# A change to a kernel

A Trainium2 kernel in Tile for eight cores. Each change is traced through the code before it is run; then its result is given, and at the end why.

## The inputs

From the reference program:

~~~python
D_MODEL = 2048
BATCH = 1
SEQ = 256
DEPTH = 1
CHUNK = 64
Q_BLOCK = 128
N_MEM = 256
EPS = 1e-6
ROPE_THETA = 500000.0
FOX_HEADS = 8
FOX_DIM = 128
FOX_W = FOX_HEADS * FOX_DIM
DIFF_HEADS = 4
DIFF_QK_DIM = 64
DIFF_V_DIM = 2 * DIFF_QK_DIM
DIFF_QK_W = DIFF_HEADS * 2 * DIFF_QK_DIM
DIFF_V_W = DIFF_HEADS * DIFF_V_DIM
ROPE_DIM = DIFF_QK_DIM // 4
MEM_HEADS = 4
MEM_DIM = 128
MEM_W = MEM_HEADS * MEM_DIM
D_FF = 5632
IN_SIZES = (FOX_W, FOX_W, FOX_W, FOX_HEADS, DIFF_QK_W, DIFF_QK_W, DIFF_V_W, MEM_W)
D_IN = sum(IN_SIZES)
kernel_name = 'hybrid_gated_fox_diffattn_macaron_block'
_drawn_inputs = setup_float32
def setup_float32(seed: int = 0) -> dict:
    key = jax.random.key(0)
    ks = iter(jax.random.split(key, 48))
    L = DEPTH
    def nrm(shape, fan_in):
        return jax.random.normal(next(ks), shape, jnp.float32) * fan_in ** -0.5
    def gain(n):
        return 1.0 + 0.05 * jax.random.normal(next(ks), (L, n), jnp.float32)
    return {
        'x': jax.random.normal(next(ks), (BATCH, SEQ, D_MODEL), jnp.float32),
        'mem': jax.random.normal(next(ks), (BATCH, N_MEM, D_MODEL), jnp.float32),
        'ffn1_pre_g': gain(D_MODEL),
        'ffn1_w_gate': nrm((L, D_MODEL, D_FF), D_MODEL),
        'ffn1_w_up': nrm((L, D_MODEL, D_FF), D_MODEL),
        'ffn1_w_down': nrm((L, D_FF, D_MODEL), D_FF),
        'ffn1_post_g': gain(D_MODEL),
        'mix_pre_g': gain(D_MODEL),
        'w_in': nrm((L, D_MODEL, D_IN), D_MODEL),
        'fox_f_bias': jax.random.uniform(next(ks), (L, FOX_HEADS), jnp.float32, 1.0, 4.0),
        'diff_lambda_q1': 0.1 * jax.random.normal(next(ks), (L, DIFF_QK_DIM), jnp.float32),
        'diff_lambda_k1': 0.1 * jax.random.normal(next(ks), (L, DIFF_QK_DIM), jnp.float32),
        'diff_lambda_q2': 0.1 * jax.random.normal(next(ks), (L, DIFF_QK_DIM), jnp.float32),
        'diff_lambda_k2': 0.1 * jax.random.normal(next(ks), (L, DIFF_QK_DIM), jnp.float32),
        'diff_head_g': gain(DIFF_V_DIM),
        'mem_norm_g': gain(D_MODEL),
        'w_mem_kv': nrm((L, D_MODEL, 2 * MEM_W), D_MODEL),
        'w_branch_fox': nrm((L, FOX_W, D_MODEL), FOX_W),
        'w_branch_diff': nrm((L, DIFF_V_W, D_MODEL), DIFF_V_W),
        'w_branch_mem': nrm((L, MEM_W, D_MODEL), MEM_W),
        'w_merge_gate': nrm((L, D_MODEL, 3 * D_MODEL), D_MODEL),
        'b_merge_gate': 0.02 * jax.random.normal(next(ks), (L, 3 * D_MODEL), jnp.float32),
        'w_out': nrm((L, D_MODEL, D_MODEL), D_MODEL),
        'mix_post_g': gain(D_MODEL),
        'ffn2_pre_g': gain(D_MODEL),
        'ffn2_w_gate': nrm((L, D_MODEL, D_FF), D_MODEL),
        'ffn2_w_up': nrm((L, D_MODEL, D_FF), D_MODEL),
        'ffn2_w_down': nrm((L, D_FF, D_MODEL), D_FF),
        'ffn2_post_g': gain(D_MODEL),
    }
def setup_float32(seed=0):
    import zlib
    import numpy as np
    out = dict(_drawn_inputs(seed))
    spreads = {}
    factors = {'diff_lambda_q1': 200.0,
     'mem_norm_g': 8.0,
     'b_merge_gate': 8.0,
     'ffn2_post_g': 3.466,
     'diff_lambda_q2': 64.0,
     'diff_lambda_k2': 64.0,
     'diff_head_g': 8.0,
     'fox_f_bias': 3.739}
    for name, (base, spread) in spreads.items():
        noise = np.random.default_rng([zlib.crc32(name.encode()), seed]).standard_normal(out[name].shape)
        drawn = base * np.exp(spread * noise) if base else spread * noise
        out[name] = __import__('jax').numpy.asarray(drawn.astype(out[name].dtype))
    for name, factor in factors.items():
        out[name] = (out[name] * factor).astype(out[name].dtype)
    return out
def setup_inputs():
    return {k: jnp.asarray(v).astype(jnp.bfloat16) for k, v in setup_float32(0).items()}
~~~

## The kernel

This version passes the check below. Parts that the changes do not touch are left out, as marked.

~~~python
import numpy as np
import ml_dtypes
from concourse import mybir
import concourse.bass as bass
BF = mybir.dt.bfloat16
F32 = mybir.dt.float32
AF = mybir.ActivationFunctionType
ALU = mybir.AluOpType
AX = mybir.AxisListType
CORES = ("core_a", "core_b", "hbm")
GROUPS = [list(range(8))]
EPS = 1e-6
NEG = -1e30
P = 128
J = 16
FL = 704
def input_shard_spec():
    col = (None, None, CORES)
    row = (None, CORES, None)
    return {
        "ffn1_w_gate": col,
        "ffn1_w_up": col,
# ... lines 23 to 32 left out
def _tables():
# ... lines 34 to 54 left out
    for r in range(8):
        cs[r, :, 0] = 1.0
        if r < 4:
# ... lines 58 to 63 left out
            um[r, :, 2] = NEG
        else:
            for blk in (0, 64):
                for off in (0, 8):
# ... lines 68 to 81 left out
class Interleaver:
    def __init__(self, free_banks):
        self.t = 0.0
        self.events = {}
        self.tasks = []
        self.free_banks = free_banks
        self.clock = {"act": 0.0, "dve": 0.0}
        self.chain = 0.0
    def op(self, engine, ns):
        end = max(self.clock[engine], self.chain) + ns
        self.clock[engine] = end
        self.chain = end + 60.0
    def add(self, gen, prio, ready=0.0):
        self.tasks.append([gen, ready, None, prio])
    def fire(self, name, delay=0.0):
        self.events[name] = max(self.t, self.chain) + delay
    def run(self):
        for e in self.clock:
            self.clock[e] = 0.0
        while self.tasks:
            best = None
            for task in self.tasks:
                gen, ready, cond, prio = task
                if cond is not None:
                    if cond[0] == "ev":
                        if cond[1] not in self.events:
                            continue
                        ready = max(ready, self.events[cond[1]])
                    elif len(self.free_banks) < cond[1]:
                        continue
                key = (0, prio) if ready <= self.t else (1, ready)
                if best is None or key < best[0]:
                    best = (key, ready, task)
            assert best is not None, "no task can run"
            _, ready, task = best
            self.t = max(self.t, ready)
# ... lines 118 to 133 left out
            elif kind == "prio":
                task[3] = val
            else:
                task[1] = self.t
                task[2] = (kind, val)
def _cols(*aps):
    sizes = [int(np.prod(a.shape[1:])) for a in aps if hasattr(a, "shape")]
    return max(sizes, default=0)
class Counted:
    def __init__(self, engine, il):
        self.engine, self.il = engine, il
    def __getattr__(self, name):
        call = getattr(self.engine, name)
        def counted(*args, **kw):
            n = _cols(*args)
            if n:
                fast = name == "tensor_copy" and all(a.dtype == BF for a in args)
                self.il.op("dve", 70.0 + (0.27 if fast else 1.04) * n)
            return call(*args, **kw)
        return counted
def kernel(tc, ins, outs):
    engines = {mybir.EngineType.PE, mybir.EngineType.Activation, mybir.EngineType.DVE, mybir.EngineType.SP}
    with tc.sbuf_pool(name="sb", bufs=1) as pool, tc.psum_pool(name="ps", bufs=1) as pp:
        with tc.sbuf_pool(name="wp", bufs=1) as wp:
            with tc.manual_schedule(engines=engines):
                _body(tc, ins, outs, pool, pp, wp)
def _body(tc, ins, outs, pool, pp, wp):
    nc = tc.nc
    out = outs[0]
    tabs = {k: nc.inline_tensor(v, name=f"tab_{k}") for k, v in _tables().items()}
    sp = nc.sync
    gq = nc.gpsimd
    mm = nc.tensor.matmul
    COL = 0.515
    free_banks = list(range(8))
    il = Interleaver(free_banks)
    held = {}
    def bank(shape, name, dt=F32):
        assert free_banks, "no free PSUM bank for " + name
        i = free_banks.pop(0)
        cnt[0] += 1
        t = pp.tile(shape, dt, name=f"{name}_{cnt[0]}", tag=f"b{i}")
        held[id(t)] = (i, t)
        return t
    def free(t):
        free_banks.append(held.pop(id(t))[0])
    cnt = [0]
    def sb(shape, dt, name, tag=None, bufs=None):
        cnt[0] += 1
        n = f"{name}_{cnt[0]}"
        return pool.tile(shape, dt, name=n, tag=tag or n, bufs=bufs)
    def big(name, tag):
        return sb([P, 4096], BF, name, tag=tag)
    def mid(shape, name):
        return sb(shape, BF, name, tag="mid", bufs=3)
    def wt(shape, dt, name, offset):
        cnt[0] += 1
        return wp.tile(shape, dt, name=f"{name}_{cnt[0]}", offset=offset)
    YB = 8 * 4 * FL * 2
    DB = 2 * YB
    table = [None]
    def need(name):
        if table[0] != name:
            nc.scalar.preload_act_table_set(name)
            il.op("act", 1280.0)
            table[0] = name
    NLE, SILU = "natural_log_exp_and_others", "silu_and_others"
    def act(dst, src, func, **kw):
        if func in (AF.Exp, AF.Ln):
            need(NLE)
        elif func == AF.Silu:
            need(SILU)
        il.op("act", 90.0 + 0.85 * _cols(src))
        return nc.scalar.activation(dst, src, func, **kw)
    V = Counted(nc.vector, il)
    loads = []
    DEPTH = 4
    def load(dst, src, depth=None):
        d = sp.dma_start(out=dst, in_=src)
        loads.append(d)
        if depth and len(loads) > depth:
            tc.add_manual_dep(
                d.ins,
                loads[-1 - depth].ins.name,
                mybir.DependencyInfo(mybir.DependencyClass.Sync, mybir.DependencyReason.DATA),
                reason="short queue ahead of the exchanges",
            )
        return d
    xt = big("x", "bigA")
    xv = xt[:].rearrange("p (h f) -> p h f", h=2)
    xsrc = ins["x"][0].rearrange("(h p) f -> p h f", h=2)
    def load_x(c):
        load(xv[:, :, c * 512 : c * 512 + 512], xsrc[:, :, c * 512 : c * 512 + 512])
    load_x(0)
    cbt = sb([P, 656], BF, "cb")
    grow = sb([P, P], BF, "grow")
    grow1 = sb([16, P], BF, "grow1")
    nc.scalar.dma_start(out=grow1[:], in_=ins["ffn1_pre_g"][:, :].rearrange("o (j p) -> (o j) p", p=P))
    nc.scalar.dma_start(out=cbt[:], in_=tabs["cb"][:, :])
    need(NLE)
    warm = sb([P, 512], BF, "warm", tag="xch", bufs=4)
    V.memset(warm[:], 0.0)
    epst = sb([P, 1], F32, "eps")
    V.memset(epst[:], EPS)
    mean2048 = sb([P, P], BF, "mean2048")
    V.memset(mean2048[:], 1.0 / 2048)
    mean128 = sb([P, P], BF, "mean128")
    V.memset(mean128[:], 1.0 / 128)
    onesf = sb([P, P], F32, "onesf")
    V.memset(onesf[:], 1.0)
    gains = ["ffn1_post_g", "mix_pre_g", "mix_post_g", "ffn2_pre_g"]
    for i, g in enumerate(gains):
        gq.dma_start(out=grow[i * 16 : i * 16 + 16, :], in_=ins[g][:, :].rearrange("o (j p) -> (o j) p", p=P))
    gq.dma_start(out=grow[70:71, :], in_=ins["diff_head_g"][:, :])
    gpid = gq.partition_id()
    bm = ins["b_merge_gate"][0, :].rearrange("(i r m p) -> i r m p", i=3, r=8, m=2)
    for i in range(3):
        gq.dma_start(out=grow[64 + 2 * i : 66 + 2 * i, :], in_=bm[i, bass.ds(gpid, 1), :, :].rearrange("a m p -> (a m) p"))
    scal = sb([P, 24], F32, "scal")
    gq.dma_start(out=scal[:], in_=tabs["scal"][bass.ds(gpid * P, P), :])
    xo = wt([32, 2048], BF, "xo", YB + 28928)
    for h in range(2):
        gq.dma_start(out=xo[h * 16 : h * 16 + 16, :], in_=ins["x"][0, bass.ds(gpid * 16 + h * 128, 16), :])
    sil = sb([P, 2, 6, P], BF, "sil")
    gmem_b = sb([P, 16], BF, "gmemb")
    gq.dma_start(out=gmem_b[:], in_=ins["mem_norm_g"][0, :].rearrange("(p j) -> p j", j=16))
    fb8 = sb([P, 8], BF, "fb8")
    gq.dma_start(out=fb8[:], in_=ins["fox_f_bias"][0:1, :].to_broadcast([P, 8]))
    lamv = sb([1, 4, 64], BF, "lamv")
    for i, n in enumerate(["diff_lambda_q1", "diff_lambda_k1", "diff_lambda_q2", "diff_lambda_k2"]):
        gq.dma_start(out=lamv[:, i, :], in_=ins[n][:, :])
    def load_gu(wg, wu, base, order, tiles, depth=None, before=None):
        gv = ins[wg][0].rearrange("(j p) f -> p j f", p=P)
        uv = ins[wu][0].rearrange("(j p) f -> p j f", p=P)
        for c in order:
            if before:
                before(c)
            t = wt([P, 2, 2 * FL], BF, f"{wg}{c}", base + c * 8 * FL)
            for q in (0, 1) if c == 0 or depth else (slice(0, 2),):
                load(t[:, q, 0:FL], gv[:, 2 * c : 2 * c + 2, :][:, q, :], depth)
                load(t[:, q, FL:], uv[:, 2 * c : 2 * c + 2, :][:, q, :], depth)
            tiles[c] = t
    def load_down(wn, tiles, depth=None):
        for n in range(4):
            t = wt([P, 6, 512], BF, f"{wn}{n}", DB + n * 6144)
            cols = slice(n * 512, n * 512 + 512)
            load(t[64:128, 0, :], ins[wn][0, 0:64, cols], depth)
            wv = ins[wn][0, 64:704, cols].rearrange("(u p) f -> p u f", p=P)
            for u in (0, 2, 4) if depth else (0,):
                n_u = min(2, 5 - u) if depth else 5
                load(t[:, 1 + u : 1 + u + n_u, :], wv[:, u : u + n_u, :], depth)
            tiles[n] = t
    gu1, wd1 = [None] * 8, [None] * 4
    memh = []
    def before_gu1(c):
        if c in (2, 4, 5):
            load_x({2: 1, 4: 2, 5: 3}[c])
        if c == 5:
            for h in range(2):
                t = wt([P, 2048], BF, "mem", YB + 33024 + h * 4096)
                load(t[:], ins["mem"][0, h * 128 : h * 128 + 128, :])
                memh.append(t[:])
    load_gu("ffn1_w_gate", "ffn1_w_up", 0, range(8), gu1, before=before_gu1)
    wkv = wt([P, J, P], BF, "wkv", YB + 24832)
    load(wkv[:], ins["w_mem_kv"][0].rearrange("(p j) f -> p j f", j=J))
    load_down("ffn1_w_down", wd1)
    pid = sp.partition_id()
    two = sp.snap(pid >= 4)
    base = sp.snap(pid * 128 + ((pid >= 1) + (pid >= 2) + (pid >= 3)) * 128)
    win = wt([P, J, 6 * P + 8], BF, "win", YB)
    wiv = ins["w_in"][0].rearrange("(j p) f -> p j f", p=P)
    def load_win(slot, n, off):
        for j in range(0, 16, 4):
            load(win[:, j : j + 4, slot * P : slot * P + n], wiv[:, j : j + 4, bass.ds(off, n)], DEPTH)
    load_win(0, P, base + two * 2184)
    load_win(2, 256, base + two * 1672 + 1024)
    load_win(4, 256, base + two * 1160 + 2048)
    load(win[:, :, 6 * P : 6 * P + 8], wiv[:, :, 3072:3080], DEPTH)
    load_win(1, P, base + two * 3592 + 128)
    cst = sb([P, 2, 256], F32, "cs")
    load(cst[:], tabs["cs"][bass.ds(pid * P, P), :].rearrange("p (a t) -> p a t", a=2), DEPTH)
    umt = sb([P, 3, P], BF, "um")
    load(umt[:], tabs["um"][bass.ds(pid * P, P), :].rearrange("p (a t) -> p a t", a=3), DEPTH)
    wgv = ins["w_merge_gate"][0].rearrange("(j p) (i f) -> p j i f", p=P, i=3)
    wgate = []
    for i in range(3):
        t = wt([P, J, 256], BF, f"wgate{i}", i * 8192)
        for j in range(0, 16, 4):
            load(t[:, j : j + 4, :], wgv[:, j : j + 4, i, bass.ds(pid * 256, 256)], DEPTH)
        wgate.append(t)
    wbr = wt([P, 16, 256], BF, "wbr", 24576)
    wfv = ins["w_branch_fox"][0].rearrange("(k p) f -> p k f", p=P)
    load(wbr[:, 0:4, :], wfv[:, 0:4, :], DEPTH)
    load(wbr[:, 4:8, :], wfv[:, 4:8, :], DEPTH)
    load(wbr[:, 8:12, :], ins["w_branch_diff"][0].rearrange("(k p) f -> p k f", p=P), DEPTH)
    load(wbr[:, 12:16, :], ins["w_branch_mem"][0].rearrange("(k p) f -> p k f", p=P), DEPTH)
    wo = wt([P, 2, 2048], BF, "wo", 32768)
    for k in range(2):
        for n in (0, 1024):
            load(wo[:, k, n : n + 1024], ins["w_out"][0, k * P : k * P + P, n : n + 1024], DEPTH)
    selc = wt([P, 8, P], BF, "selc", 40960)
    gfin_b = wt([P, 256], BF, "gfinb", 43008)
    gsrc = ins["ffn2_post_g"][0, :].rearrange("(c d) -> c d", c=8)
    load(gfin_b[:], gsrc.unsqueeze(0).to_broadcast([16, 8, 256]), DEPTH)
    gu2, wd2 = [None] * 8, [None] * 4
    ident, rotm, ones, sel = cbt[:, 0:128], cbt[:, 128:256], cbt[:, 256:384], cbt[:, 384:400]
    upper = sb([P, P], F32, "upper")
    identf = sb([P, P], F32, "identf")
    same_t = sb([P, P], F32, "samet")
    nc.gpsimd.tensor_copy(upper[:], cbt[:, 400:528])
    nc.gpsimd.tensor_copy(same_t[:], cbt[:, 528:656])
    nc.gpsimd.tensor_copy(identf[:], ident)
    upper, identf, same_t = upper[:], identf[:], same_t[:]
    wps = bank([P, 512], "warm")
    for _ in range(6):
        mm(wps[:], lhsT=warm[:, 0:128], rhs=warm[:], start=True, stop=True)
    free(wps)
    def rstd_into(dst, src):
        act(dst, src, AF.Ln, bias=epst[:])
        act(dst, dst, AF.Exp, scale=-0.5)
    def rstd_dve(dst, src):
        i32 = mybir.dt.int32
        n = dst.shape[1]
        v, t = sb([P, n], F32, "nv", tag="nv"), sb([P, n], F32, "nt", tag="nt")
        hb_ = sb([P, n], i32, "nh", tag="nh")
        V.tensor_scalar(v[:], src, EPS, None, op0=ALU.add)
        V.tensor_scalar(hb_[:], v[:].bitcast(i32), 1, None, op0=ALU.logical_shift_right)
        V.tensor_scalar(dst.bitcast(i32), hb_[:], -1, 0x5F3759DF, op0=ALU.mult, op1=ALU.add)
        for _ in range(2):
            V.scalar_tensor_tensor(t[:], dst, -0.5, dst, op0=ALU.mult, op1=ALU.mult)
            V.tensor_tensor(t[:], t[:], v[:], op=ALU.mult)
            V.scalar_tensor_tensor(dst, t[:], 1.5, dst, op0=ALU.add, op1=ALU.mult)
    def transpose_step(src, diags, gain, dst, j2, blk):
        ps = bank([P, 2, 256], "tp")
        for q in range(2):
            for h in range(2):
                mm(ps[:, q, h * 128 : h * 128 + 128], lhsT=blk(src[h], j2 * 2 + q), rhs=diags[h][:, 0:P], start=True, stop=True)
        for q in range(2):
            j = j2 * 2 + q
            if q == 0:
                act(dst[:, j, :], ps[:, q, :], AF.Copy, scale=gain[:, j : j + 1])
            else:
                V.tensor_scalar(dst[:, j, :], ps[:, q, :], gain[:, j : j + 1], None, op0=ALU.mult)
        free(ps)
    def gu_lhs(gu, j, m):
        w = gu[j // 2][:, j % 2, :]
        o = 640 if m == 10 else (m % 2) * 768 + (m // 2) * P
        return w[:, o : o + P]
    h1 = big("h1", "bigB")
    h1v = h1[:].rearrange("p (j t) -> p j t", j=J)
    gps = bank([P, 1024], "gps", BF)
    nc.tensor.transpose(gps[:, 0:16], grow1[:], ident[0:16, 0:16])
    g1T = sb([P, 16], F32, "g1T")
    V.tensor_copy(g1T[:], gps[:, 0:16])
    free(gps)
    xs_ = [xv[:, 0, :], xv[:, 1, :]]
    idents = [cbt, cbt]
    ag_s = sb([P, 1], F32, "ags")
    fbs = sb([P, 8], F32, "fbs")
    xss = sb([P, 2, 4], F32, "xss")
    xjk = mid([P, 2048], "xjunk")
    rbc = sb([P, 256], F32, "rbc", tag="yg", bufs=1)
    def x_step(j2):
        transpose_step(xs_, idents, g1T, h1v, j2, lambda s, j: s[:, j * P : j * P + P])
        if j2 % 2 == 1:
            c = j2 // 2
            cols = slice(c * 512, c * 512 + 512)
            act(xjk[:, 0:512], xs_[0][:, cols], AF.Square, accum_out=xss[:, 0, c : c + 1])
            V.scalar_tensor_tensor(xjk[:, 1024:1536], xs_[1][:, cols], 1.0, xs_[1][:, cols], op0=ALU.mult, op1=ALU.mult, accum_out=xss[:, 1, c : c + 1])
    def scale_diag(sums, dg):
        xr = sb([P, 2], F32, "xrs")
        V.tensor_reduce(xr[:], sums[:], axis=AX.X, op=ALU.add)
        V.tensor_scalar(xr[:], xr[:], 1.0 / 2048, None, op0=ALU.mult)
        rstd_into(xr[:], xr[:])
        for h in range(2):
            V.tensor_scalar(dg[:, h, :], ident, xr[:, h : h + 1], None, op0=ALU.mult)
    def scale_bcast(dst, dg):
        yield "banks", 1
        rps = bank([P, 2, P], "rbc")
        for h in range(2):
            mm(rps[:, h, :], lhsT=onesf[:], rhs=dg[:, h, :], start=True, stop=True)
        act(dst, rps[:].rearrange("p h t -> p (h t)"), AF.Copy)
        free(rps)
        yield "pe", 500
    def transpose_gains():
        gps = bank([P, 1024], "gps", BF)
        nc.tensor.transpose(gps[:, 0:71], grow[0:71, :], ident[0:71, 0:71])
        V.tensor_copy(gT[:], gps[:, 0:71])
        free(gps)
        V.scalar_tensor_tensor(ag_s[:], hg, scal[:, 4:5], scal[:, 3:4], op0=ALU.mult, op1=ALU.add)
        V.tensor_copy(fbs[:], fb8[:])
    gT = sb([P, 71], F32, "gT")
    gcol = {g: gT[:, i * 16 : i * 16 + 16] for i, g in enumerate(gains)}
    bmT = gT[:, 64:70]
    hg = gT[:, 70:71]
    xT = sb([P, 512], F32, "xT")
    def gate_up(gu, moving, order, ko, ac, sl):
        yield "banks", 3
        bk = [bank([P, 4, P], "gu2") for _ in range(3)]
        def one(m, i):
            mm(
                bk[m // 4][:, m % 4, :],
                lhsT=gu_lhs(gu, order[i], m),
                rhs=moving(order[i]),
                start=(i == 0 and m % 4 == 0),
                stop=(i == J - 1),
                skip_group_check=True,
            )
        for i in range(ko):
            for m in range(11):
                one(m, i)
            yield "pe", 11 * 128 * COL
            if i == 1:
                il.fire("ffn2")
        need(SILU)
        for b in (2, 0, 1):
            nm = min(4, 11 - 4 * b)
            for m in range(4 * b, 4 * b + nm):
                for i in range(ko, J):
                    one(m, i)
                    if i % 8 == 7:
                        yield "pe", min(8, J - ko) * 128 * COL
            v = bk[b]
            if b == 2:
                act(sl[64:128, 4, :], v[0:64, 0, :], AF.Silu)
                act(sl[0:64, 5, :], v[64:128, 0, :], AF.Silu)
                act(sl[64:128, 5, :], v[0:64, 2, :], AF.Silu)
                V.tensor_tensor(ac[:, 5, :], sl[:, 5, :], v[:, 1, :], op=ALU.mult)
            else:
                k = 2 * b
                act(sl[64:128, k : k + 2, :], v[0:64, 0:4:2, :], AF.Silu)
                act(sl[0:64, k + 1 : k + 3, :], v[64:128, 0:4:2, :], AF.Silu)
                if b == 0:
                    V.tensor_tensor(ac[64:128, 0, :], sl[64:128, 0, :], bk[2][64:128, 2, :], op=ALU.mult)
                    V.tensor_tensor(ac[:, 1, :], sl[:, 1, :], v[:, 1, :], op=ALU.mult)
                else:
                    V.tensor_tensor(ac[:, 2, :], sl[:, 2, :], bk[0][:, 3, :], op=ALU.mult)
                    V.tensor_tensor(ac[:, 3:5, :], sl[:, 3:5, :], v[:, 1:4:2, :], op=ALU.mult)
        for t in bk:
            free(t)
    gbanks = [bank([P, 2, 256], "gu") for _ in range(6)]
    KO = 12
    xdg = sb([P, 2, P], F32, "xdg", tag="xg", bufs=1)
    mdg = wt([P, 2, P], F32, "mdg", YB + 42240)
    rmem = wt([P, 256], F32, "rmem", YB + 41216)
    mss = sb([P, 2, 4], F32, "mss")
    def gu_mm(j, m, start, stop):
        mm(gbanks[m // 2][:, m % 2, :], lhsT=gu_lhs(gu1, j, m), rhs=h1v[:, j, :], start=start, stop=stop, skip_group_check=True)
    def done(gen):
        for _ in gen:
            pass
    for c in range(8):
        w = wkv[:, 2 * c : 2 * c + 2, :]
        nc.gpsimd.tensor_tensor(w, w, gmem_b[:, 2 * c : 2 * c + 2].unsqueeze(2).to_broadcast([P, 2, P]), op=ALU.mult)
    x_step(0)
    x_step(1)
    for j in range(KO):
        for m in range(11):
            gu_mm(j, m, j == 0 and m % 2 == 0, False)
        if j in (1, 3, 5, 7, 8, 9):
            x_step({1: 2, 3: 3, 5: 4, 7: 5, 8: 6, 9: 7}[j])
        if j == 9:
            scale_diag(xss, xdg)
        if j == 10:
            for c in range(4):
                cols = slice(c * 512, c * 512 + 512)
                act(xjk[:, 0:512], memh[0][:, cols], AF.Square, accum_out=mss[:, 0, c : c + 1])
                V.scalar_tensor_tensor(xjk[:, 1024:1536], memh[1][:, cols], 1.0, memh[1][:, cols], op0=ALU.mult, op1=ALU.mult, accum_out=mss[:, 1, c : c + 1])
            scale_diag(mss, mdg)
    done(scale_bcast(rbc[:], xdg))
    transpose_gains()
    need(SILU)
    act1 = sb([P, 6, 256], BF, "acts", tag="acts")
    pend = []
    sl1 = sil[:].rearrange("p a k t -> p (a k t)").rearrange("p (k t) -> p k t", k=6)
    for k in (5, 0, 1, 2, 3, 4):
        nm = 1 if k == 5 else 2
        for m in range(2 * k, 2 * k + nm):
            for j in range(KO, J):
                gu_mm(j, m, False, j == J - 1)
        gu = sb([P, 2, 256], BF, "gus", tag="xg" if k == 5 else ("t1", "t2", "gexp")[k % 3], bufs=1)
        V.tensor_tensor(gu[:, 0:nm, :], gbanks[k][:, 0:nm, :], rbc[:].unsqueeze(1).to_broadcast([P, nm, 256]), op=ALU.mult)
        free(gbanks[k])
        if k == 5:
            act(sl1[64:128, 5, :], gu[0:64, 0, :], AF.Silu)
            tail = gu
            continue
        act(sl1[64:128, k, :], gu[0:64, 0, :], AF.Silu)
        act(sl1[0:64, k + 1, :], gu[64:128, 0, :], AF.Silu)
        if pend:
            pend.pop()()
        if k == 0:
            pend.append(lambda: V.tensor_tensor(act1[64:128, 0, :], sl1[64:128, 0, :], tail[64:128, 0, :], op=ALU.mult))
        else:
            pend.append(lambda k=k, prev=prev: V.tensor_tensor(act1[:, k, :], sl1[:, k, :], prev[:, 1, :], op=ALU.mult))
        prev = gu
    pend.pop()()
    V.tensor_tensor(act1[:, 5, :], sl1[:, 5, :], prev[:, 1, :], op=ALU.mult)
    need(NLE)
    xops = bank([P, J, 32], "xo")
    for j in range(J):
        mm(xops[:, j, :], lhsT=xo[:, j * P : j * P + P], rhs=ident[0:32, 0:32], start=True, stop=True)
    act(xT[:].rearrange("p (h j t) -> p h j t", h=2, j=J), xops[:].rearrange("p j (h t) -> p h j t", h=2), AF.Copy)
    free(xops)
    def evac(ps, dst, n):
        o = n * 512
        V.tensor_copy(dst[:, o : o + 256], ps[:, 0:256])
        il.chain = il.t + 100.0
        act(dst[:, o + 256 : o + 512], ps[:, 256:512], AF.Copy)
        free(ps)
    def down(actv, wd, h, sems=1):
        part = sb([P, 2048], BF, "part", tag="xch", bufs=4)
        recv = sb([P, 2048], BF, "recv", tag="xch", bufs=4)
        for n in range(4):
            yield "banks", 1
            ps = bank([P, 512], "dn")
            for k in range(6):
                p0 = 64 if k == 0 else 0
                mm(ps[:], lhsT=actv[p0:, k, :], rhs=wd[n][p0:, k, :], start=(k == 0), stop=(k == 5))
                if k % 2 == 1:
                    yield "pe", 2 * 512 * COL
            evac(ps, part, n)
            if n == 3:
                all_to_all(part, recv, h, 1536, sems)
        return recv
    sent = []
    def in_order(cc):
        if sent:
            tc.add_manual_dep(
                cc.triggers[0].ins,
                sent[-1].ins.name,
                mybir.DependencyInfo(mybir.DependencyClass.NoSync, mybir.DependencyReason.SCHED_ONLY),
                reason="order of the exchanges",
            )
        sent.append(cc.last_trigger)
    def all_to_all(part, recv, h, cut, sems=1):
        with tc.collective(replica_groups=GROUPS, shared_outs=[recv[:]], sems=sems, stream=f"a2a{h}") as cc:
            pieces = (slice(0, cut), slice(cut, 2048))
            incs = [
                cc.remote_dma_broadcast_einops(
                    recv[:, cols], part[:, cols], remote_sem=cc.sems[i % sems], rearrange="R (S p) f -> S (R p) f", sizes=dict(S=8, p=16)
                )
                for i, cols in enumerate(pieces)
            ]
            in_order(cc)
            if sems == 1:
                cc.wait_inc(cc.sems[0], sum(incs), acquire=[recv[:]])
            else:
                for i, cols in enumerate(pieces):
                    cc.wait_inc(cc.sems[i], incs[i], acquire=[recv[:, cols]])
    def all_gather(dsts, srcs, stream):
        n = len(dsts)
        with tc.collective(replica_groups=GROUPS, shared_outs=list(dsts), sems=n, stream=stream) as cc:
            incs = [
                cc.remote_dma_broadcast_einops(dsts[i], srcs[i], remote_sem=cc.sems[i], repeat="R p f -> S p R f")
                for i in range(n)
            ]
            in_order(cc)
            for i in range(n):
                cc.wait_inc(cc.sems[i], incs[i], acquire=[dsts[i]])
    URGENT, BULK = 0, 10
    A2A_NS, AG_NS = 4800, 4000
    def square_sum(src, name, rstd):
        sq = sb([P, 256], BF, name, tag="sq", bufs=2)
        act(sq[:], src, AF.Square)
        yield "sync", 100
        yield "banks", 1
        ps = bank([P, 512], "ms")
        for j in range(J):
            mm(ps[:, 0:16], lhsT=mean2048[:], rhs=sq[:, j * 16 : j * 16 + 16], start=(j == 0), stop=(j == J - 1))
        r = sb([P, 16], F32, "rstd", tag="rstd", bufs=4)
        rstd(r[:], ps[:, 0:16])
        free(ps)
        yield "pe", 250
        return r
    def bc_j(r):
        return r[:].unsqueeze(1).to_broadcast([P, 16, 16])
    def bc_t(g):
        return g.unsqueeze(2).to_broadcast([P, 16, 16])
    def jt(ap):
        return ap.rearrange("p (j t) -> p j t", j=16)
    def post_norm(recv, xres, gpost, gpre, factor, name, rstd):
        yield "banks", 2
        ps = bank([P, 512], "rs")
        for j in range(J):
            mm(ps[:, j * 16 : j * 16 + 16], lhsT=recv[:, j * P : j * P + P], rhs=sel, start=True, stop=True)
        yield "pe", 250
        y = ps[:, 0:256]
        yg = sb([P, 256], F32, "yg", tag="yg", bufs=1)
        V.scalar_tensor_tensor(jt(yg[:]), jt(y), factor, bc_t(gpost), op0=ALU.mult, op1=ALU.mult)
        r = yield from square_sum(y, "sqa", rstd)
        free(ps)
        xn = sb([P, 256], F32, name, tag=name, bufs=1)
        V.tensor_tensor(jt(yg[:]), jt(yg[:]), bc_j(r), op=ALU.mult)
        V.tensor_tensor(xn[:], yg[:], xres, op=ALU.add)
        yield "sync", 0
        xg = sb([P, 256], F32, "xg", tag="xg", bufs=1)
        V.tensor_tensor(jt(xg[:]), jt(xn[:]), bc_t(gpre), op=ALU.mult)
        r2 = yield from square_sum(xn[:], "sqb", rstd)
        hb = sb([P, 256], BF, "hb", tag="hb", bufs=2)
        V.tensor_tensor(jt(hb[:]), jt(xg[:]), bc_j(r2), op=ALU.mult)
        return xn, hb
    hmix = big("hmix", "bigB")
    hmv = hmix[:].rearrange("p (h r j t) -> p h r j t", h=2, r=8, j=16)
    kmem = sb([P, 256], BF, "kmemb")
    vmem = sb([P, 2, P], BF, "vmemb")
    a_s, b_s = scal[:, 2:3], scal[:, 3:4]
    lsc = sb([P, 4], F32, "lsc")
    def memory():
        mT = big("mT", "bigA")
        mTv = mT[:].rearrange("p (j t) -> p j t", j=J)
        for j2 in range(8):
            yield "banks", 1
            ps = bank([P, 2, 256], "tp")
            for q in range(2):
                for h in range(2):
                    blk = memh[h].rearrange("t (p j) -> t j p", j=J)[:, 2 * j2 + q, :]
                    mm(ps[:, q, h * P : h * P + P], lhsT=blk, rhs=ident, start=True, stop=True)
            if j2 % 2 == 0:
                act(mTv[:, 2 * j2 : 2 * j2 + 2, :], ps[:], AF.Copy)
            else:
                V.tensor_copy(mTv[:, 2 * j2 : 2 * j2 + 2, :], ps[:])
            free(ps)
            yield "pe", 4 * 128 * COL
        yield from scale_bcast(rmem[:], mdg)
        yield "sync", 0
        yield "banks", 1
        kps = bank([P, 512], "kmem")
        for j in range(J):
            mm(kps[:, 0:256], lhsT=wkv[:, j, :], rhs=mTv[:, j, :], start=(j == 0), stop=(j == J - 1))
            if j % 4 == 3:
                yield "pe", 4 * 256 * COL
        mine = sb([P, 256], BF, "kvmine", tag="hb", bufs=2)
        V.tensor_tensor(mine[:], kps[:, 0:256], rmem[:], op=ALU.mult)
        free(kps)
        every = mid([P, 8, 256], "kvall")
        all_gather([every[:]], [mine[:]], "m")
        lw = sb([1, 2, 64], F32, "lw")
        V.tensor_tensor(lw[:], lamv[:, 0:4:2, :], lamv[:, 1:4:2, :], op=ALU.mult)
# ... lines 673 to 709 left out
    FS = 128.0**-0.5
# ... lines 711 to 721 left out
        def qk(ps, m, slot):
            for j in range(J):
                mm(ps[:, m, :], lhsT=win[:, j, slot * P : slot * P + P], rhs=hv[:, :, j, :], start=(j == 0), stop=(j == J - 1))
                if j % 8 == 7:
                    yield "pe", 8 * 128 * COL
# ... lines 727 to 779 left out
    def softmax(ps, nk, nm):
        mx = sb([P, 1], F32, "mx", tag="mx" + nm, bufs=2)
        V.tensor_reduce(mx[:], ps, axis=AX.X, op=ALU.max, negate=True)
        pr = sb([P, 256], BF, "pr", tag="pr" + nm, bufs=2)
        rs = sb([P, 2], F32, "rs", tag="rs" + nm, bufs=2)
        act(pr[:, 0:nk], ps, AF.Exp, bias=mx[:], accum_out=rs[:, 0:1])
        return pr, rs
    def diag(rs, scalar, nm):
        V.reciprocal(rs[:, 1:2], rs[:, 0:1])
        dg = sb([P, P], BF, "dga", tag="dga" + nm, bufs=2)
        if scalar is None:
            V.tensor_scalar(dg[:], ident, rs[:, 1:2], None, op0=ALU.mult)
        else:
            V.tensor_scalar(dg[:], ident, rs[:, 1:2], scalar, op0=ALU.mult, op1=ALU.mult)
        return dg
    def attend(h, q1, qu):
# ... lines 796 to 798 left out
        def forget(ps, slot):
            if h == 1:
                mm(ps[:, 0:P], lhsT=lfb[0][:, slot, :], rhs=upper, start=False, stop=False, **kw)
                mm(ps[:, P:256], lhsT=lfb[0][:, slot, :], rhs=onesf[:], start=False, stop=False, **kw)
            mm(ps[:, nk - P : nk], lhsT=lfb[h][:, slot, :], rhs=upper, start=False, stop=True, **kw)
# ... lines 804 to 812 left out
        if h == 0:
            mm(fps[:, 0:P], lhsT=q1[:], rhs=k1[:, 0:P], start=True, stop=False, **kw)
            mm(fps[:, P:256], lhsT=q1[:], rhs=kmem[:, P:256], start=False, stop=False, **kw)
            mm(fps[:, 0:256], lhsT=ident, rhs=umt[:, 1:3, :].rearrange("p a t -> p (a t)"), start=False, stop=False, **kw)
        else:
            mm(fps[:, 0:256], lhsT=q1[:], rhs=k1[:], start=True, stop=False, **kw)
            mm(fps[:, P:256], lhsT=ident, rhs=umt[:, 1, :], start=False, stop=False, **kw)
# ... lines 820 to 851 left out
        for b in range(2):
            vv = vmem[:, 1, :] if (h == 0 and b == 1) else v1[:, b, :]
            mm(yfps[:], lhsT=vv, rhs=pf[:, b, :], start=(b == 0), stop=(b == 1))
        yield "pe", 4 * 128 * COL
# ... lines 856 to 872 left out
        all_gather([yall[:]], [y[:].rearrange("p a t -> p (a t)")], f"ag{h}")
        yield "prio", URGENT + h
        yield "sync", AG_NS
        return yall
    gate_out = [[None, None], [None, None]]
    def gates(h):
        hv = hmv[:, h]
        yield "ev", f"hmix{h}"
        for m in range(2):
            yield "banks", 2
            ps = bank([P, 3, P], "gt")
            for i in range(3):
                for j in range(J):
                    mm(ps[:, i, :], lhsT=wgate[i][:, j, m * P : m * P + P], rhs=hv[:, :, j, :], start=(j == 0), stop=(j == J - 1))
                    if j % 8 == 7:
                        yield "pe", 8 * 128 * COL
            il.add(gate_values(h, m, ps), URGENT + (3 if h else 0.5), il.t)
    def gate_values(h, m, ps):
        yield "wait", 100
        if h == 1:
            yield "ev", "sent1"
        for i in range(3):
            V.tensor_scalar(ps[:, i, :], ps[:, i, :], bmT[:, 2 * i + m : 2 * i + m + 1], -43.0, op0=ALU.add, op1=ALU.max)
        if h == 1:
            yield "sync", 0
        act(ps[:], ps[:], AF.Exp, scale=-1.0)
        if h == 1:
            yield "sync", 0
        act(ps[:], ps[:], AF.Ln, bias=1.0)
        if h == 1:
            yield "sync", 0
        g = sb([P, 3, P], BF, "gate", tag="gate", bufs=4)
        act(g[:], ps[:], AF.Exp, scale=-1.0)
        free(ps)
        gate_out[h][m] = g
        il.fire(f"gates{h}{m}")
    def merge(h, yall):
        mg = sb([P, 2, P], BF, "mg", tag="mg", bufs=2)
        br = []
        if h == 1:
            yield "ev", "sent1"
        for m in range(2):
            yield "banks", 2
            il.fire(f"br{h}")
            ps = bank([P, 3, P], "br")
            for i, (f, n) in enumerate([(0, 8), (8, 4), (12, 4)]):
                for k in range(n):
                    r, sl = (k // 2, k % 2) if i == 0 else (4 + k, i - 1)
                    mm(ps[:, i, :], lhsT=wbr[:, f + k, m * P : m * P + P], rhs=yall[:, r, sl * P : sl * P + P], start=(k == 0), stop=(k == n - 1))
                yield "pe", n * 128 * COL
            br.append(ps)
        yield "ev", f"gates{h}0"
        yield "ev", f"gates{h}1"
        for m in range(2):
            pr = sb([P, 3, P], F32, "mprod", tag="gexp", bufs=1)
            V.tensor_tensor(pr[:], br[m][:], gate_out[h][m][:], op=ALU.mult)
            free(br[m])
            V.tensor_tensor(pr[:, 0, :], pr[:, 0, :], pr[:, 1, :], op=ALU.add)
            V.tensor_tensor(mg[:, m, :], pr[:, 0, :], pr[:, 2, :], op=ALU.add)
        il.fire(f"mg{h}")
        yield "sync", 0
        if h == 1:
            yield "ev", "ffn2"
        part = sb([P, 2048], BF, "pmix", tag="xch", bufs=4)
        recv = sb([P, 2048], BF, "rmix", tag="xch", bufs=4)
        for n in range(4):
            yield "banks", 1
            ps = bank([P, 512], "wo")
            for m in range(2):
                mm(ps[:], lhsT=mg[:, m, :], rhs=wo[:, m, n * 512 : n * 512 + 512], start=(m == 0), stop=(m == 1))
            evac(ps, part, n)
            if n == 3:
                all_to_all(part, recv, h, 1024)
            yield "pe", 1024 * COL
        return recv
    gfin = wt([P, 256], F32, "gfin", 43520)
    def half(h):
        yield "prio", BULK + h
        yield "wait", 1300
        rc = yield from down(act1[:, :, h * P : h * P + P], wd1, h)
        yield "prio", URGENT + h
        yield "sync", A2A_NS + 1500 * h
        x1, hb = yield from post_norm(rc, xT[:, h * 256 : h * 256 + 256], gcol["ffn1_post_g"], gcol["mix_pre_g"], 0.5, f"x1{h}", rstd_into)
        all_gather([hmix[:, h * 2048 : h * 2048 + 2048].rearrange("p (r f) -> p r f", r=8)], [hb[:]], f"ag{h}")
        il.fire(f"hmix{h}", AG_NS)
        il.fire(f"hsent{h}")
        yield "sync", AG_NS
        yield "prio", URGENT + 4 + h
        q = yield from project(h)
        yield "prio", URGENT + h
        yall = yield from attend(h, *q)
        rc = yield from merge(h, yall)
        yield "sync", A2A_NS - 1600
        x2, hb = yield from post_norm(rc, x1[:], gcol["mix_post_g"], gcol["ffn2_pre_g"], 1.0, f"x2{h}", rstd_dve if h else rstd_into)
        if h == 0:
            h2s.append(big("h2", "bigA"))
        h2 = h2s[0]
        all_gather([h2[:, h * 2048 : h * 2048 + 2048].rearrange("p (r f) -> p r f", r=8)], [hb[:]], f"ag{h}")
        if h == 0:
            il.fire("sent1")
        xs = sb([P, 2, 16, 8], F32, "xs", tag="xs", bufs=1)
        act(xs[:], x2[:].rearrange("p (c b t) -> p b t c", c=8, b=2), AF.Copy)
        if h == 0:
            V.tensor_scalar(gfin[:], gfin_b[:], 0.5, None, op0=ALU.mult)
            nc.gpsimd.memset(selc[:], 0.0)
            for c in range(8):
                nc.gpsimd.tensor_copy(selc[:, c, :].rearrange("p (t k) -> p t k", k=8)[:, :, c], sel)
        yield "sync", 100
        yield "banks", 1
        ps = bank([P, 2, P], "xr")
        for b in range(2):
            nc.tensor.transpose(ps[:, b, :], xs[:, b].rearrange("p t c -> p (t c)"), identf)
        xr = sb([P, 256], F32, "xr", tag=f"x1{h}", bufs=1)
        act(xr[:], ps[:].rearrange("p b d -> p (b d)"), AF.Copy)
        free(ps)
        yield "pe", 430
        yield "wait", AG_NS
        yield "prio", BULK + h
        hv = h2[:].rearrange("p (h r j t) -> p h r j t", h=2, r=8, j=16)[:, h]
        order = [2 * c + q for c in range(7, -1, -1) for q in range(2)]
        yield from gate_up(gu2, lambda j: hv[:, :, j, :], order, 12 if h == 0 else 0, act2[:, h], sil[:, h])
        yield "sync", 0
        need(NLE)
        rc = yield from down(act2[:, h], wd2, h, 2 if h else 1)
        yield "prio", URGENT + 2 + h
        yield "sync", A2A_NS
        yield "banks", 2
        ps = bank([P, 512], "fin")
        for c in range(8):
            mm(ps[:, 0:256], lhsT=selc[:, c, :], rhs=rc[:, c * 256 : c * 256 + 256], start=(c == 0), stop=(c == 7))
        yield "pe", 2048 * COL
        jk = sb([P, 256], BF, "jk2", tag="sq", bufs=2)
        ss = sb([P, 1], F32, "ssf", tag="ssf", bufs=2)
        act(jk[:], ps[:, 0:256], AF.Square, accum_out=ss[:])
        yg = sb([P, 256], F32, "ygf", tag="yg", bufs=1)
        V.tensor_tensor(yg[:], ps[:, 0:256], gfin[:], op=ALU.mult)
        free(ps)
        yield "sync", 0
        sps = bank([P, 512], "sst")
        mm(sps[:, 0:1], lhsT=same_t, rhs=ss[:], start=True, stop=True)
        yield "pe", 300
        r = sb([P, 1], F32, "rf", tag="rf", bufs=2)
        rstd_into(r[:], sps[:, 0:1])
        free(sps)
        ob = sb([P, 256], BF, "ob", tag="hb", bufs=2)
        V.scalar_tensor_tensor(ob[:], yg[:], r[:], xr[:], op0=ALU.mult, op1=ALU.add)
        fin = mid([P, 8, 256], "finall")
        ov = out[0, h * 128 : h * 128 + 128, :].rearrange("(r t) (c d) -> (t c) r d", r=8, c=8)
        parts = (slice(0, 64), slice(64, 128)) if h else (slice(0, 128),)
        all_gather([fin[p] for p in parts], [ob[p] for p in parts], f"ag{h}")
        for i, p in enumerate(parts):
            (nc.scalar if i else sp).dma_start(out=ov[p], in_=fin[p])
    def ffn2_loads():
        yield "ev", "mem"
        load_gu("ffn2_w_gate", "ffn2_w_up", YB, range(7, 5, -1), gu2, 4)
        yield "ev", "projected"
        load_gu("ffn2_w_gate", "ffn2_w_up", YB, range(5, -1, -1), gu2, 4)
        load_down("ffn2_w_down", wd2, DEPTH)
    def keep_clock(start, end, n, pause=0.0):
        yield "ev", start
        for _ in range(n):
            if end in il.events:
                return
            yield "banks", 1
            ps = bank([P, 512], "warm")
            mm(ps[:], lhsT=ident, rhs=cbt[:, 0:512], start=True, stop=True)
            free(ps)
            yield "pe", 512 * COL
            if pause:
                yield "wait", pause
    h2s = []
    act2 = sb([P, 2, 6, P], BF, "act2", tag="acts")
    il.add(ffn2_loads(), -1)
    il.add(half(0), 0)
    il.add(half(1), 1)
    il.add(memory(), BULK + 0.5)
    il.add(gates(0), URGENT + 4.5)
    il.add(gates(1), BULK + 3)
    il.add(keep_clock("hsent0", "project0", 10), 99)
    il.add(keep_clock("y1", "br1", 20, 0.0), 99)
    il.run()
~~~

## The check

Each version is built for the chip and then run in the instruction-level simulator with its race detector on. The run must end, and the outputs must be finite and agree with the reference within bounds. A version can fail by a data race, a semaphore race, a deadlock, NaN or inf, wrong values, a read of memory that it has not written, or a refusal by the build. The simulator fills memory that was never written with NaN and refuses most reads of bytes that still belong to an earlier tile. Tile gives a tile its slot at its first write; tiles of one tag take their slots in the order in which the code first writes them, while other ready work may be reordered; a deadlock over slots is found when the kernel is built.

## Change 1, to the kernel above

~~~diff
--- before.py
+++ after.py
@@ -277,6 +277,8 @@
         for n in range(4):
             t = wt([P, 6, 512], BF, f"{wn}{n}", DB + n * 6144)
             cols = slice(n * 512, n * 512 + 512)
+            if not depth:
+                nc.gpsimd.memset(t[0:64, 0, :], 0.0)
             load(t[64:128, 0, :], ins[wn][0, 0:64, cols], depth)
             wv = ins[wn][0, 64:704, cols].rearrange("(u p) f -> p u f", p=P)
             for u in (0, 2, 4) if depth else (0,):
@@ -504,6 +506,7 @@
     transpose_gains()
     need(SILU)
     act1 = sb([P, 6, 256], BF, "acts", tag="acts")
+    nc.gpsimd.memset(act1[0:64, 0, :], 0.0)
     pend = []
     sl1 = sil[:].rearrange("p a k t -> p (a k t)").rearrange("p (k t) -> p k t", k=6)
     for k in (5, 0, 1, 2, 3, 4):
@@ -548,8 +551,7 @@
             yield "banks", 1
             ps = bank([P, 512], "dn")
             for k in range(6):
-                p0 = 64 if k == 0 else 0
-                mm(ps[:], lhsT=actv[p0:, k, :], rhs=wd[n][p0:, k, :], start=(k == 0), stop=(k == 5))
+                mm(ps[:], lhsT=actv[:, k, :], rhs=wd[n][:, k, :], start=(k == 0), stop=(k == 5))
                 if k % 2 == 1:
                     yield "pe", 2 * 512 * COL
             evac(ps, part, n)
@@ -990,6 +992,8 @@
         yield "prio", BULK + h
         hv = h2[:].rearrange("p (h r j t) -> p h r j t", h=2, r=8, j=16)[:, h]
         order = [2 * c + q for c in range(7, -1, -1) for q in range(2)]
+        if h == 0:
+            V.memset(act2[0:64, :, 0, :], 0.0)
         yield from gate_up(gu2, lambda j: hv[:, :, j, :], order, 12 if h == 0 else 0, act2[:, h], sil[:, h])
         yield "sync", 0
         need(NLE)
~~~

### Trace

1. The hunks in order.
   - `load_down`: adds `nc.gpsimd.memset(t[0:64, 0, :], 0.0)` under `if not depth`, on tiles of pool `wp` at `DB + n * 6144`.
   - After `act1 = sb(...)`: adds a GpSimd memset of `act1[0:64, 0, :]`, tag "acts".
   - `down`: drops `p0`, so the k=0 matmul takes all 128 partitions of `actv[:, 0, :]` and `wd[n][:, 0, :]`. PSUM banks and accumulation flags stay.
   - `half`: adds `V.memset(act2[0:64, :, 0, :], 0.0)` when h is 0, before `gate_up`. No semaphore, bank or pool tag is added.

2. What does the wider matmul need? At k=0, K goes from 64 (partitions 64..127) to 128, and both operands start at partition 0. The 64 extra rows add zero only if both operands hold finite values with a zero on one side. So four regions need a writer: rows 0..63 of chunk 0 in `act1`, `act2`, each `wd1[n]` and each `wd2[n]`. `start=(k == 0)` and `stop=(k == 5)` are unchanged, and the 512 fp32 output columns still fill one bank.

3. `wd1`: the call is `load_down("ffn1_w_down", wd1)`, so `depth` is None and `not depth` is true. For n=0..3 the memset writes partitions 0..63, columns 0..511 of chunk 0. The DMA `load(t[64:128, 0, :], ...)` writes the other half, and `wv` (640 rows, five chunks of 128) fills chunks 1 to 5. The two writes to chunk 0 are on disjoint partitions. An SBUF memset is a GpSimd operation in the Trainium skill's list for that engine. Every byte of `wd1[n]` now has a writer; this region closes.

4. `act1`: does anything overwrite or miss the zeros? For k=0 the pending lambda writes `act1[64:128, 0, :]`; the k=1..4 lambdas and the final line write chunks 1 to 5 whole. The memset covers `act1[0:64, 0, :]`, 256 columns, both halves h. The operands are disjoint in partition, and Tile tracks GpSimd-to-PE dependencies between tile accesses. The first FFN's `down` therefore reads only written bytes: 0 times 0 in rows 0..63.

5. `act2`: its tag "acts" is shared with `act1`. By the tag default of `bufs=1` there is one slot, taken at the first write, which is now `V.memset`. Does that come before the last reader of `act1`, half 1's `down(act1[:, :, 128:256], wd1, 1)`? Half 0 reaches the memset only after projection, attention, merge, two exchanges and `yield "wait", AG_NS`. Half 1's `down` needs only `yield "wait", 1300`, banks and matmul turns. The old first write was already in `gate_up`, in the b=2 block. Part of `run` is left out, so the exact turn is not formed, but the printed waits put half 1's `down` far earlier. The region `act2[0:64, :, 0, :]` covers both h. `gate_up` then writes `ac[64:128, 0, :]` and chunks 1 to 5. `Counted` sees an argument of 2 * 128 = 256 columns, which alters the clock model.

6. `wd2`: who writes rows 0..63 of chunk 0? The call is `load_down("ffn2_w_down", wd2, DEPTH)` with `DEPTH = 4`. `not depth` is false, so no memset is issued for n=0, 1, 2 or 3. Writers of the n=0 tile are `load(t[64:128, 0, :], ...)` and three loads with u=0, 2, 4 that fill chunks 1-2, 3-4 and 5. Rows 0..63 of chunk 0 get nothing under this name.

7. Do the earlier zeros remain there usefully? The `wd2` offset is the same `DB + n * 6144`, size 6 * 512 * 2 = 6144 bytes. DB is 2 * 45056 = 90112. `gu2` runs from 45056 in steps of 5632 and ends at 90112, so it does not touch these bytes. Physically the zeros of `wd1[n]` would survive. They were written under the `wd1` tile, however; `wd2[n]` is a new `wt` tile at that offset, and the check refuses most reads of bytes that still belong to an earlier tile.

8. The first such read: `down(act2[:, h], wd2, h, 2 if h else 1)`, h=0, n=0, k=0, `rhs=wd[n][:, k, :]`. It reads partitions 0..127 of `wd2[0]`, 64 of them unwritten by that tile. No branch avoids it. Zero in `act2` does not help, because the refusal falls on the operand read itself.

9. Weighing. The first FFN is covered on both operands, and `act2` is covered by its memset. The `wd2` rows are not covered on any schedule, since the guard that skips them is a Python constant. The order of `act2` against `act1` is only a remote doubt. The forecast is a refused read of another tile's leftover bytes, in the second FFN's down projection.

Verdict before the run: it reads memory that it has not written, or goes out of bounds (chance of passing: 7 in 100).

### Result

The version read memory that it had not written, or went out of bounds.

~~~text
concourse.bass_interp.WorkerFailure: Worker process crashed during simulation: 1 (exit code 1), 2 (exit code 1), 3 (exit code 1), 4 (exit code 1), 5 (exit code 1), 6 (exit code 1), 7 (exit code 1), 8 (exit code 1)
Worker 1 raised RuntimeError: Attempt to read data for sbuf tensor ffn2_w_down0_229_1469 (id: 160) accessed memory that's potentially conflicting with
- ffn1_w_down0_27_183 (line 191, id: 32)
(The other workers' errors are in this exception's `raised`, and on stderr.)
~~~

## Trying a fix

Step 8 names the read. Tensor `ffn2_w_down0_229_1469` (id 160) is `wd2[0]`; the conflicting `ffn1_w_down0_27_183` (line 191, id 32) is `wd1[0]` at the same offset. `if not depth` skips the memset for `wd2`, so dropping that guard gives all four tiles zeros.

~~~diff
--- before.py
+++ after.py
@@ -278,6 +278,5 @@
             t = wt([P, 6, 512], BF, f"{wn}{n}", DB + n * 6144)
             cols = slice(n * 512, n * 512 + 512)
-            if not depth:
-                nc.gpsimd.memset(t[0:64, 0, :], 0.0)
+            nc.gpsimd.memset(t[0:64, 0, :], 0.0)
             load(t[64:128, 0, :], ins[wn][0, 0:64, cols], depth)
             wv = ins[wn][0, 64:704, cols].rearrange("(u p) f -> p u f", p=P)
~~~

All four `wd2` tiles get 64 zero rows beside the loaded ones, and `act2` already has its zeros, so both operands are written and the extra products are zero. Bytes and banks stay the same. The new risk is four GpSimd memsets that wait for the last `wd1` matmuls and stand in the queue near the exchanges; those matmuls need only `act1` and `wd1` as data, so a deadlock is unlikely. Chance of passing: 86 in 100.

The patched version passed the check.

The run confirms that both `down` calls per half now read only written rows, and that the four GpSimd fills of `wd2` bring no deadlock or race in the simulator; the patched version was not run on a chip. The patch cures the fault and keeps the whole change.

## Why change 1 failed

The rule that decides the case comes from the check: most reads of bytes that still belong to an earlier tile are refused under a later tile's name, this matmul's operand read among them, even where they hold the wanted value. Before the change, `p0 = 64 if k == 0 else 0` kept both operands to the rows that are written, so neither down projection needed a fill.

On a chip (not run) the failing version would likely give right values: the old bytes are the zeros written for `wd1`, nothing printed lands on them between, and `act2[0:64, :, 0, :]` is zeroed, so the extra rows add zero times zero. Only the checker objects.

The trace in hindsight. The forecast was right. Step 6 decided it: with `DEPTH` passed, "`not depth` is false, so no memset is issued". Step 7 matched the offsets: 6 * 512 * 2 = 6144, 2 * 45056 = 90112, and `gu2` ending at 45056 + 8 * 5632 = 90112. Step 8 named the read that the check refused.

Step 5 miscounted the exchanges: half 0 issues five before the memset, which are those in `down`, after the first `post_norm`, in `attend`, in `merge` and after the second `post_norm`. The slip only understates how late the memset comes. Step 5 also rested partly on `run`, whose lines are partly left out. The patched version keeps `V.memset(act2[0:64, :, 0, :], 0.0)` and passes, which settles that doubt for the simulator. The same pass supports steps 3 and 4 on `wd1` and `act1`.

To carry over. When a matmul is widened over partitions that a load leaves out, check each call of the shared loader for a guard that skips the new fill, and check whether a later tile at the same offset gets its own write.
